# A change to a kernel

A Trainium2 kernel in Tile. Each change is traced through the code before it is run; then its result is given, and at the end why.

## The inputs

From the reference program:

~~~python
D_MODEL = 1024
BATCH = 1
SEQ = 256
DEPTH = 1
D_MIX = D_MODEL
D_SSM = D_MIX // 2
D_ATTN = D_MIX - D_SSM
SSM_GROUP = 16
N_SSM_GROUPS = D_SSM // SSM_GROUP
SSM_STATE = 64
DT_MIN = 1e-3
DT_MAX = 1e-1
HEAD_DIM = 64
N_HEADS = D_ATTN // HEAD_DIM
MOBA_BLOCK = 256
MOBA_TOPK = 3
Q_CHUNK = 16
D_FF = -(-8 * D_MODEL // (3 * 256)) * 256
RMS_EPS = 1e-6
kernel_name = "hybrid_s5_moba_block"
_first_inputs = setup_inputs
_narrow_inputs = setup_inputs
~~~

The reference program's inputs, by name, type and shape:

~~~text
x: float32 [1, 256, 1024]
g_pre_mix: float32 [1, 1024]
w_in: float32 [1, 1024, 2048]
ssm_a_re: float32 [1, 32, 64]
ssm_a_im: float32 [1, 32, 64]
ssm_log_dt: float32 [1, 32]
ssm_b_re: float32 [1, 32, 64, 16]
ssm_b_im: float32 [1, 32, 64, 16]
ssm_c_re: float32 [1, 32, 16, 64]
ssm_c_im: float32 [1, 32, 16, 64]
ssm_d: float32 [1, 32, 16]
w_glu: float32 [1, 512, 512]
b_glu: float32 [1, 512]
g_ssm_out: float32 [1, 512]
g_attn_out: float32 [1, 512]
w_out: float32 [1, 1024, 1024]
g_post_mix: float32 [1, 1024]
g_pre_ffn: float32 [1, 1024]
w_gate: float32 [1, 1024, 2816]
w_up: float32 [1, 1024, 2816]
w_down: float32 [1, 2816, 1024]
g_post_ffn: float32 [1, 1024]
~~~

## The kernel

This version passes the check below. Parts that the changes do not touch are left out, as marked.

~~~python
import math
from contextlib import ExitStack
import concourse.bass as bass
import concourse.tile as tile
from concourse import mybir
from concourse.masks import make_identity
from concourse._compat import with_exitstack
F32 = mybir.dt.float32
F32R = mybir.dt.float32r
I32 = mybir.dt.int32
AF = mybir.ActivationFunctionType
ALU = mybir.AluOpType
P = 128
D = 1024
DH = 512
S = 256
NT = 2
NK = D // P
# ... lines 19 to 21 left out
GP = 16
HG = GP // 2
T4 = 4
NC = S // T4
EPS = 1e-6
RND = 12582912.0
NEG = -1.0e30
N_LATE = 6
N_HELD = 2
# ... lines 31 to 42 stand in the diff
def _split_const(v, bits):
    parts = []
    for b in bits:
        q = 2.0 ** (b - math.floor(math.log2(abs(v))) - 1)
        parts.append(math.floor(v * q) / q)
# ... lines 48 to 59 left out
):
    nc = tc.nc
    const = ctx.enter_context(tc.tile_pool(name="const", bufs=1))
    act = ctx.enter_context(tc.tile_pool(name="act", bufs=1))
    work = ctx.enter_context(tc.tile_pool(name="work", bufs=2))
    small = ctx.enter_context(tc.tile_pool(name="small", bufs=2))
    psum = ctx.enter_context(tc.tile_pool(name="psum", bufs=8, space=bass.MemoryType.PSUM))
    ring = ctx.enter_context(tc.tile_pool(name="ring", bufs=1))
    mixer = ExitStack()
    attn = ctx.enter_context(tc.tile_pool(name="attn", bufs=1))
    ssm = mixer.enter_context(tc.tile_pool(name="ssm", bufs=1))
    engines = {"a": nc.scalar, "v": nc.vector, "p": nc.gpsimd}
    def on(key, usual):
        return engines[ENG.get(key, usual)]
    def cp(key, out, in_, usual="a"):
        e = engines.get(key) or on(key, usual)
        e.copy(out=out, in_=in_) if e is nc.scalar else e.tensor_copy(out=out, in_=in_)
    def scaled(key, out, in_, s, usual="a"):
        if on(key, usual) is nc.scalar:
            nc.scalar.activation(out=out, in_=in_, func=AF.Copy, scale=s)
        else:
            ts(out, in_, s, ALU.mult)
    def bank(name):
        return psum.tile([P, 512], F32, name=name, tag="b")
    def junk():
        return junk_pool[0].tile([P, DH], F32, name="junk", tag="k2" if junk_pool[0] is work else "junk",
                                 bufs=4 if junk_pool[0] is work else 1)
# ... lines 87 to 89 left out
    def k4(name, shape, dt=F32):
        return attn.tile(list(shape), dt, name=name, tag="k4", bufs=9)
    def tt(out, a, b, op, eng=None):
        return (eng or nc.vector).tensor_tensor(out=out, in0=a, in1=b, op=op)
    def stt(out, a, s, b, op0, op1):
        return nc.vector.scalar_tensor_tensor(out=out, in0=a, scalar=s, in1=b, op0=op0, op1=op1)
    def ts(out, a, s1, op0, s2=None, op1=ALU.bypass, eng=None):
        return (eng or nc.vector).tensor_scalar(out=out, in0=a, scalar1=s1, scalar2=s2, op0=op0, op1=op1)
    tiled = lambda w: w[0].rearrange("(kt p) n -> p kt n", p=P)
    w_in_v, w_glu_v, w_out_v, w_gate_v, w_up_v, w_down_v = map(tiled, (w_in, w_glu, w_out, w_gate, w_up, w_down))
    pieces = []
    for sec in (0, 1, 2, 3):
        for hk in range(2):
            pieces.append((w_in_v[:, 4 * hk:4 * hk + 4, 512 * sec:512 * (sec + 1)], 4))
    GLU = len(pieces)
    pieces.append((w_glu_v, 4))
    for kt in (4, 6, 0, 2):
        pieces.append((w_out_v[:, kt:kt + 2, :], 2))
    FFN = len(pieces)
    for g in range(NG):
        gs = slice(256 * g, 256 * (g + 1))
        pieces.append((w_gate_v[:, :, gs], 8))
        pieces.append((w_up_v[:, :, gs], 8))
        if g:
            pieces += [(w_down_v[:, 2 * d:2 * d + 2, :], 2) for d in ((0, 1) if g == 1 else (g,))]
    def split_out(key, hi, lo, src, eng=None):
        cp(key, hi, src)
# ... lines 117 to 123 stand in the diff
                if i > GLU + 2 and self.late is None:
                    return
                src, nk = pieces[i]
                ks = slice(h * nk // 2, (h + 1) * nk // 2)
                pool, n_raw = (ring, 3) if i < GLU + 3 or (2 * i + h) % 6 < 3 else (self.late, 3)
                raw = pool.tile([P, 1024], F32, name="raw", tag="raw", bufs=n_raw)
                for c, k in self.cuts(len(self.raw), nk // 2):
                    nc.sync.dma_start(out=raw[:, c].rearrange("p (k n) -> p k n", k=len(k)), in_=src[:, ks][:, k[0]:k[-1] + 1])
                self.raw.append(raw)
        def cuts(self, n, nk):
            m = nk if n < N_FINE else 1
            return [(slice(1024 * j // m, 1024 * (j + 1) // m), range(nk * j // m, nk * (j + 1) // m)) for j in range(m)]
        def conv(self, n):
            while self.converted < min(n, 2 * len(pieces)):
                i, h = divmod(self.converted, 2)
# ... lines 139 to 157 stand in the diff
        (ah, al), (bh, bl) = lhs, rhs
        nc.tensor.matmul(out=acc, lhsT=ah, rhs=bh, start=start, stop=False)
        nc.tensor.matmul(out=acc, lhsT=ah, rhs=bl, start=False, stop=False)
        nc.tensor.matmul(out=acc, lhsT=al, rhs=bh, start=False, stop=stop)
    x_v = x[0].rearrange("(t c j) d -> t j c d", t=NT, j=T4)
    out_v = out[0].rearrange("(t c j) d -> t j c d", t=NT, j=T4)
    x_sb = [act.tile([P, D], F32, name=f"x{t}") for t in range(NT)]
# ... lines 165 to 169 left out
    b_nat = ssm.tile([32, 2048], F32, name="b_nat", tag="k8", bufs=3)
    c_nat = ssm.tile([32, 2048], F32, name="c_nat", tag="k8", bufs=3)
# ... lines 172 to 200 left out
    def rsqrt_mean(parts, n, tag, scale=1.0):
        s, v, y, q = (small.tile([P, m], F32, name=nm, tag=tag + nm) for nm, m in (("ss", 2), ("rv", 1), ("ry", 1), ("rq", 1)))
        for i, a in enumerate(parts):
            if on(f"sq{tag}{i}", "a") is nc.scalar:
                nc.scalar.activation(out=junk(), in_=a, func=AF.Square, accum_out=s[:, i:i + 1])
# ... lines 206 to 221 stand in the diff
        ts(d, ident, r, ALU.mult, scale, ALU.mult)
        return d
    def transposed(key, src, t, dst, nkt, gain=None, diag=None):
        cols = slice(P * t, P * (t + 1))
        for k0 in range(0, nkt, 4):
            tp = bank("tp")
            for i in range(4):
                o, a = tp[:, P * i:P * (i + 1)], src[:, P * (k0 + i):P * (k0 + i + 1)]
                if diag is None:
# ... lines 231 to 245 stand in the diff
            tasks[name] = fn(*args)
            return fn
        return add
# ... lines 249 to 268 stand in the diff
        for i in range(N_WARM):
            nc.tensor.matmul(out=wp[:, 0:P], lhsT=ones, rhs=ones, start=True, stop=True)
            yield
    @task("x")
    def load_x():
        for t in range(NT):
            for j in range(T4):
                (nc.scalar if t else nc.sync).dma_start(out=x_sb[t][32 * j:32 * j + 32, :], in_=x_v[t, j])
            yield
    @task("lg")
# ... lines 279 to 281 left out
    @task("lp")
# ... lines 283 to 303 left out
    par = const.tile([P, 80], F32, name="par")
    a_ri = par[:, 0:32].rearrange("p (r g) -> p r g", r=2)
    a_re, a_im, l_dt, d_sk = (par[:, GP * i:GP * (i + 1)] for i in range(4))
    gain_pre, gain_ssm, gain_att = par[:, 64:72], par[:, 72:76], par[:, 76:80]
    id32 = ident[0:32, 0:32]
    @task("z")
    def blanks():
        for i, b in enumerate(blank):
            on(f"z{i}", "p").memset(b, 0.0)
            yield
    @task("par")
    def parameters():
        after("lp")
# ... lines 317 to 321 left out
        nc.vector.tensor_copy(out=par[:, 0:64], in_=gt[:, 0:64])
        yield
    @task("g2")
    def mixer_gains():
        nc.sync.dma_start(out=b_glu_sb, in_=b_glu.broadcast_to([P, DH]))
        nc.sync.dma_start(out=gains2[0:4, :], in_=rows(g_ssm_out))
        nc.sync.dma_start(out=gains2[4:8, :], in_=rows(g_attn_out))
        gt = bank("gt")
        nc.tensor.transpose(out=gt[:, 0:32], in_=gains2, identity=id32)
# ... lines 331 to 357 stand in the diff
    def project_u():
        u_ps.extend(bank("u_ps") for _ in range(NT))
        for hk in range(2):
            w = W.get(hk)
# ... lines 362 to 368 stand in the diff
    @task("r")
# ... lines 370 to 377 stand in the diff
            yield
    def sm(name, n=1, dt=F32, tag=None):
        return ssm.tile([P, GP] if n == 1 else [P, n, GP], dt, name=name, tag=tag or name)
    def exp_exact(out, src):
        a, m, k, r = (sm("exp_" + n) for n in "amkr")
# ... lines 383 to 396 stand in the diff
        tt(q1, a, wide(b[:, 0]), ALU.mult)
        tt(q2, a, wide(b[:, 1]), ALU.mult)
        tt(z[:, :, 0], q1[:, :, 0], q2[:, :, 1], ALU.subtract)
        tt(z[:, :, 1], q1[:, :, 1], q2[:, :, 0], ALU.add)
    dt, mag, ang, ard, rnd, red, ared = (sm(n) for n in ("dt", "mag", "ang", "ard", "rnd", "red", "ared"))
    trig = sm("trig", 2)
    mag4, fr, fh = sm("mag4"), sm("fr"), sm("fh")
    lam = ssm.tile([P, T4, 2, GP], F32, name="lam")
    cf = ssm.tile([P, T4, 2, GP], F32, name="cf")
    lam_in = sm("lam_in", T4)
    a_g, lam_g = sm("a_g", 2), sm("lam_g", 4)
    def regrouped(key, dst, src):
        for g in range(2):
            for a in range(2):
                cp(f"{key}{g}{a}", dst[64 * a:64 * (a + 1), :, g:GP:2], src[64 * g:64 * (g + 1), :, a:GP:2], "v")
    @task("ag")
    def regrouped_a():
        after("par")
        regrouped("ag", a_g, a_ri)
        yield
# ... lines 417 to 461 stand in the diff
    @task("fr")
    def frequencies():
        after("la")
        tt(mag4, mag, mag, ALU.mult)
        ts(fr, red, 0.5 / math.pi, ALU.mult)
        tt(mag4, mag4, mag4, ALU.mult)
        ts(fh, fr, 3072.0, ALU.add, 3072.0, ALU.subtract)
        tt(fr, fr, fh, ALU.subtract)
# ... lines 470 to 472 left out
    @task("bt")
    def transposed_b():
        after("lb")
# ... lines 476 to 481 left out
    @task("ct")
    def transposed_c():
        after("lc z")
# ... lines 485 to 498 stand in the diff
        after("u r")
# ... lines 500 to 505 stand in the diff
    @task("rr")
    def factors_row():
        after("r")
# ... lines 509 to 536 stand in the diff
        t1 = k2("bt", (P, HG // 2, T4, 2, 16))
        shp = [P, T4, HG, 16]
        order = lambda x: x.rearrange("p q j g h -> p j q g h")
        w_r, w_i = (cf[:, :, n, gs].unsqueeze(3).broadcast_to(shp) for n in range(2))
# ... lines 541 to 547 stand in the diff
            tp = bank("tp")
# ... lines 549 to 558 stand in the diff
        kp = bank("kp")
        for i in range(HG // 2):
            g0 = HG * hf + 2 * i
# ... lines 562 to 564 left out
                                 start=(i == 0 and n == 0), stop=(i == HG // 2 - 1 and n == 1))
            yield
        kv = kp[:, 0:32 * HG].rearrange("p (q g a h) -> p g q a h", a=2, g=2, h=16)
# ... lines 568 to 574 stand in the diff
        after("par")
        last = slice(P - 32, P)
        diag_d.append(k2("diag_d", (P, GP, 32))[last])
        tt(diag_d[0], ident[last, last].unsqueeze(1).broadcast_to([32, GP, 32]),
           d_sk[last].unsqueeze(2).broadcast_to([32, GP, 32]), ALU.mult, on("dd", "p"))
        yield
    @task("tf")
    def toeplitz_rest():
        after("dd to0 to1")
        last = slice(P - 32, P)
        tt(toep[last, :, T4 - 1], toep[last, :, T4 - 1], diag_d.pop(), ALU.add, on("tf", "p"))
# ... lines 586 to 588 left out
    qk = ssm.tile([P, 2, 4, S], F32, name="qk", tag="k8", bufs=3)
    def project_t(sec):
        after("xt")
        acc = [bank("qk_ps") for _ in range(2)]
        for hk in range(2):
            w = W.get(2 + 2 * sec + hk)
# ... lines 595 to 611 left out
    def project_v():
        after("xt r")
        v_ps = [bank("v_ps") for _ in range(NT)]
        for hk in range(2):
            w = W.get(6 + hk)
            for t in range(NT):
                for i in range(4):
                    k = 4 * hk + i
                    mm3(v_ps[t], x_pair(k, t), w[i], k == 0, k == NK - 1)
                    yield
        v_sb.append(k4("v_sb", (P, NT, NH, HD)))
        for t in range(NT):
            scaled(f"v{t}", v_sb[0][:, t], v_ps[t].rearrange("p (h d) -> p h d", h=NH), r_tok[t])
# ... lines 625 to 628 left out
    @task("ph")
    def phases():
        after("fr")
        sph = k4("sph", (P, 3, GP, 2, 8))
        sa, sb, sc = (sph[:, i] for i in range(3))
# ... lines 634 to 657 stand in the diff
    def ssm_states(hf):
        after(f"ut bm{hf} ph")
        if not st:
            st.update({n: k4(n, (P, GP, NC)) for n in ("yr", "yi", "t1", "t2")})
        gs = slice(HG * hf, HG * (hf + 1))
        yr, yi, t1, t2 = (st[n][:, gs] for n in ("yr", "yi", "t1", "t2"))
        flat = lambda t: t.rearrange("p g c -> p (g c)")
        sp = [bank("s_ps") for _ in range(2)]
        for i in range(HG):
            for s, bm in zip(sp, (bm_r, bm_i)):
                nc.tensor.matmul(out=s[:, NC * i:NC * (i + 1)], lhsT=bm[:, HG * hf + i],
                                 rhs=u_t[:, :, HG * hf + i, :], start=(i == 0), stop=(i == HG - 1))
            if i % 2:
# ... lines 671 to 693 stand in the diff
        after(f"ss{hf} om tf")
        if not z_act:
            z_act.append(k4("z_act", (P, NT, GP, 32)))
        gs = slice(HG * hf, HG * (hf + 1))
        yp = bank("yp")
        for i in range(HG):
            gp = HG * hf + i
            o = yp[:, NC * i:NC * (i + 1)]
            nc.tensor.matmul(out=o, lhsT=toep[:, gp].rearrange("p i h -> p (i h)"), rhs=u_t[:, :, gp, :],
                             start=(i == 0), stop=False)
            for n, (cm, xx) in enumerate(((cm_r, st["t1"]), (cm_i, st["t2"]))):
                nc.tensor.matmul(out=o[:, 1:], lhsT=cm[:, gp].rearrange("p k g h -> p (k g h)"),
# ... lines 706 to 711 stand in the diff
    mask = const.tile([P, 2 * P], F32, name="mask")
    @task("mk")
    def causal_mask():
# ... lines 715 to 721 left out
    mx = [small.tile([P, NH], F32, name="mx") for _ in range(NT)]
    sums = [small.tile([P, NH], F32, name="sums") for _ in range(NT)]
    sc_sb = {}
    def scores(n, t, h0, nh):
        after("q k mk r")
        nk = P * (t + 1)
        sc = sc_sb[n] = k4("sc", (P, nh, nk))
        sp = [bank("sp") for _ in range(2)]
        for i in range(nh):
            h = h0 + i
            rw = slice(HD * (h % 2), HD * (h % 2 + 1))
            nc.tensor.matmul(out=sp[h % 2][:, nk * (i // 2):nk * (i // 2 + 1)],
                             lhsT=qk[rw, 0, h // 2, P * t:P * (t + 1)], rhs=qk[rw, 1, h // 2, 0:nk],
                             start=(i < 2), stop=(i >= nh - 2))
        yield
        for i in range(nh):
            h = h0 + i
# ... lines 739 to 744 stand in the diff
    def exponents(n, t, h0, nh):
        after(f"sc{n}")
        sc = sc_sb[n]
        for i in range(nh):
# ... lines 749 to 764 stand in the diff
        sc = sc_sb.pop(n)
        if h0 == 0:
            av[t] = bank("av")
        pt = k4("pt", (P, nh, t + 1, P))
        for n in range(2):
            tp = bank("tp")
# ... lines 771 to 776 stand in the diff
            h = h0 + i
            for kt in range(t + 1):
# ... lines 779 to 781 left out
    def attended(t):
        after("wt1 wt2 g2" if t else "wt0 g2")
        nc.vector.reciprocal(out=sums[t], in_=sums[t])
# ... lines 785 to 792 stand in the diff
        y_sb[t] = k2("y")
        nc.vector.transpose(out=y_sb[t], in_=z_act[0][:, t].rearrange("p g c -> p (g c)"))
# ... lines 795 to 802 stand in the diff
        if not w_glu_parts:
            w_glu_parts.extend(W.get(GLU))
# ... lines 805 to 820 stand in the diff
        after(f"nm{t}" if half else f"at{t}")
        if half not in w_o:
            w_o[half] = W.get(GLU + 1 + 2 * half) + W.get(GLU + 2 + 2 * half)
        w = w_o[half]
        cols = slice(P * t, P * (t + 1))
        for n in range(2):
            first = acc[t][n] is None
            if first:
                acc[t][n] = bank("o_ps")
            for i in range(4):
# ... lines 831 to 837 stand in the diff
        for g in (g_post_mix, g_pre_ffn, g_post_ffn):
            row = k4("g_row", (P, D))
            nc.sync.dma_start(out=row, in_=g.broadcast_to([P, D]))
            g_rows.append(row)
        yield
    pools = {}
    @task("close")
    def mixer_done():
        after("so0 so1 sc0 sc1 sc2")
        mixer.close()
# ... lines 848 to 873 stand in the diff
            hx.extend([k4("hx", (P, 4, S), F32R) for _ in range(2)] for _ in range(2))
        xg = k4("xg", (P, D))
        halves = [slice(DH * n, DH * (n + 1)) for n in range(2)]
        diag = None
# ... lines 878 to 892 stand in the diff
                mm3(gu[:, S * n:S * (n + 1)], tuple(p[:, P * b:P * (b + 1)] for p in w[k]),
                    tuple(a[:, k % 4] for a in hx[k // 4]), n == 0 and k == 0, n == 1 and k == NK - 1)
    def gate_up_by_token(gu, t, pair):
        for n, w in enumerate(pair):
# ... lines 897 to 902 stand in the diff
        tt(f, f, gu[:, S:], ALU.mult)
        return f
    def parts(f, place=None, eng=None):
        fh, fl = place or (pools["ffn"].tile([P, S], F32R, name=m, tag=m, bufs=4) for m in ("fh", "fl"))
        split_out("fh", fh, fl, f, eng)
        return fh, fl
    def down(f, w, t, first, last, halves=(0, 1)):
        cols = slice(P * t, P * (t + 1))
        for n in halves:
            mm3(acc[t][n], tuple(a[:, cols] for a in f), tuple(p[:, DH * n:DH * (n + 1)] for p in w), first, last)
    first_w, ft = {}, {}
    def first_groups(t, g):
        after(f"hx{t}")
# ... lines 916 to 924 stand in the diff
            nc.tensor.transpose(out=ft[g][:, S * b + P * t:S * b + P * (t + 1)],
                                in_=f[:, P * b:P * (b + 1)], identity=ident)
        yield
    for hf in range(2):
        task(f"bm{hf}", hf)(input_matrices)
        task(f"to{hf}", hf)(toeplitz)
        task(f"ss{hf}", hf)(ssm_states)
        task(f"so{hf}", hf)(ssm_out)
        task("qk"[hf], hf)(project_t)
# ... lines 934 to 937 left out
    for t in range(NT):
        task(f"at{t}", t)(attended)
        task(f"yt{t}", t)(mixer_output)
        task(f"gl{t}", t)(gate)
        task(f"nm{t}", t)(gated_norm)
        for i in range(2):
            task(f"po{i}{t}", i, t)(project_out)
            task(f"ff{t}{i}", t, i)(first_groups)
        task(f"re{t}", t)(mixed)
        task(f"hx{t}", t)(ffn_input)
    run(ORDER)
    assert finished == set(tasks), set(tasks) - finished
    dbg("mix_hi", mix[0].bitcast(F32)); dbg("mix_lo", mix[1].bitcast(F32))
    dbg("x1", x_sb[0])
    acc = [[bank("f_ps") for _ in range(2)] for _ in range(NT)]
    late = []
    for g in range(2):
        w = W.get(FFN + 4 + g)
        late += [(parts(ft[g][:, S * b:S * (b + 1)]), w[b], g == 0 and b == 0) for b in range(2)]
    for g in range(2, NG):
        W.conv(2 * (FFN + 3 * g + 6))
        wg, wu, wd = (W.get(FFN + 3 * g + i) for i in range(3))
        held = k4("held", (P, 2, 2, S), F32R) if g >= NG - N_HELD else None
        for b in range(2):
            gu = bank("gu")
            gate_up(gu, b, (wg, wu))
            while late and g < NG - N_HELD:
                f, w, first = late.pop(0)
                for t in range(NT):
                    down(f, w, t, first, False)
            place = (held[:, b, 0], held[:, b, 1]) if held is not None else None
            late.append((parts(gated_linear(gu), place, on("fl", "v")), wd[b], False))
    for t in range(NT):
        for n in range(2):
# ... lines 972 to 978 stand in the diff
def kernel(**inputs):
    import numpy as _np
    import concourse.bacc as _bacc
    import concourse.tile as _tile
    from concourse import mybir as _mybir
    from concourse.bass_utils import run_bass_kernel_spmd as _run
    nc = _bacc.Bacc("TRN2", target_bir_lowering=False, num_devices=1)
    arrays, args = {}, []
    for name in _INS:
        a = _np.ascontiguousarray(inputs[name])
        arrays[f"in_{name}_dram"] = a
        args.append(nc.dram_tensor(f"in_{name}_dram", a.shape, _mybir.dt.from_np(a.dtype), kind="ExternalInput").ap())
    args.append(nc.dram_tensor("out_0_dram", (1, S, D), F32, kind="ExternalOutput").ap())
# ... lines 992 to 995 left out
~~~

## The check

Each version is built for the chip and then run in the instruction-level simulator with its race detector on. The run must end, and the outputs must be finite and agree with the reference within bounds. A version can fail by a data race, a semaphore race, a deadlock, NaN or inf, wrong values, a read of memory that it has not written, or a refusal by the build. The simulator fills memory that was never written with NaN and refuses most reads of bytes that still belong to an earlier tile. Tile gives a tile its slot at its first write; tiles of one tag take their slots in the order in which the code first writes them, while other ready work may be reordered; a deadlock over slots is found when the kernel is built. The race detector takes semaphore waits and drains, with what follows from them, as order. Queue order serves between TensorE's matmuls and transposes, except in the row-tile case below; on another engine it does not order a compute instruction's write after an earlier compute instruction's read, whatever the distance. It also counts as data races, when nothing orders them, two engines on one PSUM bank and 32-partition quadrant, reads included; two matmuls from different row tiles of one tiling mode into one bank and quadrant; and two Pool instructions in which different Q7 cores both read or both write the same 16 partitions, the cores being counted from each operand's start partition. A wait on an engine's compute instruction covers its earlier compute instructions. Most reads of SBUF or PSUM bytes last written under another tensor's name are refused, padding included.

## Change 1, to the kernel above

~~~diff
--- before.py
+++ after.py
@@ -31,12 +31,12 @@
 N_WARM = 11
 N_FINE = 3
 ORDER = """
-wm x:1 lp lg x lw z:2 par la:1 la xt:2 z xt cv:10 r u:2 cv:9 lc mk lb u:5 bt ct:1 cv:3 rr q:19 ag cf u q:1 fr k:1 ph
-k:16 ct bm0 k om dd q:3 to0 q:2 ut bm1 ss0 q v:4 to1 tf ss1 sc1 sc0 v so0:1 g2 sc2 ex0 wt0:2 so0 so1 ex2 wt0 ex1
-wt1:2 yt0 wt1 wt2:2 at0 gr gl0 yt1 wt2 po00 nm0 close po10 at1 cv gl1 po01:1 nm1 po01 po11:2 re0 hx0 po11 cv:13 re1
-ff01:1 ff00:1 hx1 ff01 ff00 ff11 ff10
+wm x:1 lp lg x lw z:2 par xt:1 xt:2 z xt u:16 la r xs lc mk lb u cv:3 lo:3 ag bt ct fr ph rr cv:1 lo:1 q:16 cf2 cv:2 lo:2 q bm0:6 ut
+cv:2 lo:2 k:16 bm0 cf3 om dd cv:2 lo:2 k to0 bm1 ss0 cv:2 lo:2 v:16 cv:1 lo:1 v to1 tf ss1 sc1 sc0 cv lo so0 g2 sc2 ex0 wt0 so1 ex2 wt0 ex1
+wt1 yt0 wt2 cv:1 lo:1 at0 gr gl0 yt1 cv:2 lo:2 po00 nm0 close po10 at1 gl1 po01 nm1 po11 re0 hx0 cv:3 lo:3 cv:3 lo:3 re1
+ff01 ff00 hx1 ff11 ff10
 """
-ON_POOL = set()
+PLAIN = (0, 1)
 ON_DVE = {(10, 0), (10, 1), (15, 0)}
 ENG = {"fm11": "p", "ma00": "v", "ma01": "v", "ma10": "v", "ma11": "v", "ms01": "v", "na0": "v", "na1": "v",
        "ns0": "v", "sqr00": "v", "sqrx1": "v", "xt1": "v", "z1": "v", "z2": "v"}
@@ -117,7 +117,7 @@
         tt(lo, src, hi.bitcast(F32), ALU.subtract, eng)
     class Weights:
         def __init__(self):
-            self.ready, self.raw, self.converted, self.late = {}, [], 0, None
+            self.ready, self.raw, self.converted, self.late, self.lows = {}, [], 0, None, []
         def load(self, n):
             while len(self.raw) < min(n, 2 * len(pieces)):
                 i, h = divmod(len(self.raw), 2)
@@ -139,19 +139,28 @@
                 self.load(self.converted + 1)
                 if self.converted >= len(self.raw):
                     return
-                nk = pieces[i][1] // 2
-                m = 2 * (i - GLU - 1) + h
-                pool, n_w = (ring, 5) if m < 4 or m % 11 in (0, 1, 2, 3, 10) else (self.late, N_LATE)
-                hi, lo = (pool.tile([P, 1024], F32R, name=m, tag=m, bufs=n_w) for m in ("w_hi", "w_lo"))
-                eng = nc.gpsimd if (i, h) in ON_POOL else nc.vector
-                for c, _ in self.cuts(self.converted, nk):
-                    split_out("v" if (i, h) in ON_DVE else "a", hi[:, c], lo[:, c], self.raw[self.converted][:, c], eng)
-                hi, lo = (w.rearrange("p (k n) -> p k n", k=nk) for w in (hi, lo))
-                self.ready.setdefault(i, []).extend((hi[:, k], lo[:, k]) for k in range(nk))
+                nk, raw = pieces[i][1] // 2, self.raw[self.converted]
+                if i in PLAIN:
+                    self.ready.setdefault(i, []).extend(raw.rearrange("p (k n) -> p k n", k=nk)[:, k] for k in range(nk))
+                else:
+                    m = 2 * (i - GLU - 1) + h
+                    pool, n_w = (ring, 5) if m < 4 or m % 11 in (0, 1, 2, 3, 10) else (self.late, N_LATE)
+                    hi, lo = (pool.tile([P, 1024], F32R, name=m, tag=m, bufs=n_w) for m in ("w_hi", "w_lo"))
+                    for c, _ in self.cuts(self.converted, nk):
+                        cp("v" if (i, h) in ON_DVE else "a", hi[:, c], raw[:, c])
+                        self.lows.append((i, lo[:, c], raw[:, c], hi[:, c]))
+                    hi, lo = (w.rearrange("p (k n) -> p k n", k=nk) for w in (hi, lo))
+                    self.ready.setdefault(i, []).extend((hi[:, k], lo[:, k]) for k in range(nk))
                 self.raw[self.converted] = None
                 self.converted += 1
+        def low(self, n):
+            for _ in range(min(n, len(self.lows))):
+                _, lo, raw, hi = self.lows.pop(0)
+                tt(lo, raw, hi.bitcast(F32), ALU.subtract)
         def get(self, i, ahead=0):
             self.conv(2 * (i + 1 + ahead))
+            while self.lows and self.lows[0][0] <= i:
+                self.low(1)
             return self.ready.pop(i)
     W = Weights()
     def mm3(acc, lhs, rhs, start, stop):
@@ -206,16 +215,24 @@
             else:
                 nc.vector.tensor_tensor_reduce(out=junk(), in0=a, in1=a, scale=1.0, scalar=0.0, op0=ALU.mult,
                                                op1=ALU.add, accum_out=s[:, i:i + 1])
+            yield
         if len(parts) == 2:
             stt(v, s[:, 0:1], n * EPS, s[:, 1:2], ALU.add, ALU.add)
         else:
             ts(v, s[:, 0:1], n * EPS, ALU.add)
+        yield
         ts(y.bitcast(I32), v.bitcast(I32), -0.5, ALU.mult, float(0x5F3759DF), ALU.add)
+        yield
         stt(q, y, v, y, ALU.mult, ALU.mult)
+        yield
         stt(q, q, -10.0 / 3.0, q, ALU.add, ALU.mult)
+        yield
         stt(y, q, 5.0, y, ALU.add, ALU.mult)
+        yield
         stt(q, y, v, y, ALU.mult, ALU.mult)
+        yield
         stt(y, q, -64.0 / 3.0, y, ALU.add, ALU.mult)
+        yield
         return y, scale * math.sqrt(n) * -27.0 / 1024.0
     def diagonal(r, scale):
         d = small.tile([P, P], F32, name="dg", tag="dg")
@@ -231,15 +248,22 @@
                     nc.tensor.transpose(out=o, in_=a, identity=ident)
                 else:
                     nc.tensor.matmul(out=o, lhsT=a, rhs=diag, start=(i == 0), stop=(i == 3))
+            yield
             if gain is None:
-                split_out(key, dst[0][:, k0:k0 + 4, cols], dst[1][:, k0:k0 + 4, cols], tp.rearrange("p (k t) -> p k t", k=4))
+                hi, lo, v = dst[0][:, k0:k0 + 4, cols], dst[1][:, k0:k0 + 4, cols], tp.rearrange("p (k t) -> p k t", k=4)
+                cp(key, hi, v)
+                yield
+                tt(lo, v, hi.bitcast(F32), ALU.subtract)
+                yield
                 continue
             for i in range(4):
                 g = gain[:, k0 + i:k0 + i + 1]
                 hi, lo = (d[:, k0 + i, cols] for d in dst)
                 v = tp[:, P * i:P * (i + 1)]
                 scaled(f"{key}{i}", hi, v, g)
+                yield
                 stt(lo, v, g, hi.bitcast(F32), ALU.mult, ALU.subtract)
+                yield
     tasks, finished = {}, set()
     def task(name, *args):
         def add(fn):
@@ -249,20 +273,39 @@
     def after(names):
         missing = [n for n in names.split() if n not in finished]
         assert not missing, missing
+    traced, last = [0], {}
+    pinned = (nc.tensor.engine, nc.vector.engine, nc.scalar.engine)
+    def pin(each=True):
+        ins = nc.cur_bb.bb.instructions
+        for i in ins[traced[0]:]:
+            if i.engine in pinned:
+                if i.engine in last:
+                    tc.add_manual_dep(i, last[i.engine], mybir.DependencyInfo(
+                        mybir.DependencyClass.NoSync, mybir.DependencyReason.DATA), reason="order")
+                if each:
+                    last[i.engine] = i.name
+        traced[0] = len(ins)
     def run(order):
         for entry in order.split():
             name, _, n = entry.partition(":")
             if name == "cv":
                 W.conv(W.converted + int(n or 1))
+                pin()
+                continue
+            if name == "lo":
+                W.low(int(n or 1))
+                pin()
                 continue
             if name == "lw":
                 W.load(len(W.raw) + int(n or 1))
+                pin()
                 continue
             for _ in range(int(n or 1000)):
                 if name in finished:
                     break
                 if next(tasks[name], tasks) is tasks:
                     finished.add(name)
+                pin()
     @task("wm")
     def warm_up():
         wp = bank("wp")
@@ -331,27 +374,36 @@
         nc.vector.tensor_copy(out=par[:, 72:80], in_=gt[:, 0:8])
         yield
     xt = [act.tile([P, NK, S], F32R, name=m, tag=m) for m in ("xt_hi", "xt_lo")]
-    have = set()
+    have, xf = set(), []
     @task("xt")
     def transposed_x():
         after("lg x")
         gt = bank("gt")
         nc.tensor.transpose(out=gt[:, 0:32], in_=gains, identity=id32)
         nc.vector.tensor_copy(out=gain_pre, in_=gt[:, 0:8])
+        yield
         tps = [bank("tp") for _ in range(NK // 2)]
+        xf.extend(k4("xf", (P, 4, S)) for _ in range(2))
         for t in range(NT):
             for k in range(NK):
                 nc.tensor.transpose(out=tps[k // 2][:, S * (k % 2) + P * t:S * (k % 2) + P * (t + 1)],
                                     in_=x_sb[t][:, P * k:P * (k + 1)], identity=ident)
             yield
         for k in range(NK):
-            g, v = gain_pre[:, k:k + 1], tps[k // 2][:, S * (k % 2):S * (k % 2 + 1)]
-            scaled(f"xt{k}", xt[0][:, k], v, g)
-            stt(xt[1][:, k], v, g, xt[0][:, k].bitcast(F32), ALU.mult, ALU.subtract)
+            scaled(f"xt{k}", xf[k // 4][:, k % 4], tps[k // 2][:, S * (k % 2):S * (k % 2 + 1)], gain_pre[:, k:k + 1])
             have.add(k)
             yield
+    @task("xs")
+    def split_x():
+        after("xt")
+        for h in range(2):
+            ks = slice(4 * h, 4 * h + 4)
+            cp(f"xs{h}", xt[0][:, ks], xf[h])
+            yield
+            tt(xt[1][:, ks], xf[h], xt[0][:, ks].bitcast(F32), ALU.subtract)
+            yield
     def x_pair(k, t):
-        assert k in have
+        assert "xs" in finished
         return tuple(a[:, k, P * t:P * (t + 1)] for a in xt)
     u_ps = []
     @task("u")
@@ -362,7 +414,9 @@
             for i in range(4):
                 for t in range(NT):
                     k = 4 * hk + i
-                    mm3(u_ps[t], x_pair(k, t), w[i], k == 0, k == NK - 1)
+                    assert k in have
+                    nc.tensor.matmul(out=u_ps[t], lhsT=xf[k // 4][:, k % 4, P * t:P * (t + 1)], rhs=w[i],
+                                     start=k == 0, stop=k == NK - 1)
                     yield
     r_tok, q_scale = [], []
     SC = HD ** -0.5
@@ -370,8 +424,9 @@
     def token_factors():
         after("x")
         for t in range(NT):
-            r, c = rsqrt_mean([x_sb[t][:, DH * n:DH * (n + 1)] for n in range(2)], D, "r0")
+            r, c = yield from rsqrt_mean([x_sb[t][:, DH * n:DH * (n + 1)] for n in range(2)], D, "r0")
             ts(r, r, c, ALU.mult)
+            yield
             r_tok.append(r)
             q_scale.append(small.tile([P, 1], F32, name="q_scale"))
             ts(q_scale[t], r, SC, ALU.mult)
@@ -383,14 +438,20 @@
         e = sm("exp_e", dt=I32)
         ts(a, src, -87.0, ALU.max, 88.0, ALU.min)
         ts(m, a, 1.0 / math.log(2.0), ALU.mult, RND + 127.0, ALU.add)
+        yield
         ts(k, m, RND + 127.0, ALU.subtract)
         ts(e, m.bitcast(I32), 23, ALU.logical_shift_left)
+        yield
         stt(r, k, -LN2[0], a, ALU.mult, ALU.add)
         stt(r, k, -LN2[1], r, ALU.mult, ALU.add)
         ts(a, r, 1.0 / 5040.0, ALU.mult)
+        yield
         for c in (720.0, 120.0, 24.0, 6.0, 2.0, 1.0):
             stt(a, a, 1.0 / c, r, ALU.add, ALU.mult)
+            if c in (120.0, 6.0):
+                yield
         stt(out, a, 1.0, e.bitcast(F32), ALU.add, ALU.mult)
+        yield
     def cmul(z, a, b, n):
         q1, q2 = (ssm.tile([P, n, 2, GP], F32, name=m, tag=m) for m in ("q1", "q2"))
         wide = lambda c: c.unsqueeze(1).unsqueeze(1).broadcast_to([P, n, 2, GP])
@@ -417,45 +478,57 @@
     @task("la")
     def eigenvalues():
         after("par")
-        exp_exact(dt, l_dt)
+        yield from exp_exact(dt, l_dt)
         tt(ang, a_im, dt, ALU.mult)
         ts(rnd, ang, 0.5 / math.pi, ALU.mult, RND, ALU.add)
         ts(rnd, rnd, RND, ALU.subtract)
+        yield
         stt(red, rnd, -TWO_PI[0], ang, ALU.mult, ALU.add)
         stt(red, rnd, -TWO_PI[1], red, ALU.mult, ALU.add)
         stt(red, rnd, -TWO_PI[2], red, ALU.mult, ALU.add)
+        yield
         ts(red, red, -3.1415925, ALU.max, 3.1415925, ALU.min)
         stt(ared, red, -1.0, red, ALU.mult, ALU.max)
+        yield
         nc.scalar.activation(out=trig[:, 1], in_=red, func=AF.Sin)
         nc.scalar.activation(out=trig[:, 0], in_=ared, func=AF.Sin, scale=-1.0, bias=half_pi)
         yield
         tt(ard, a_re, dt, ALU.mult)
-        exp_exact(mag, ard)
+        yield from exp_exact(mag, ard)
         tt(lam[:, 0], trig, mag.unsqueeze(1).broadcast_to([P, 2, GP]), ALU.mult)
         yield
-    @task("cf")
+    @task("cf2")
     def coefficients():
         after("la")
         after("ag")
         cmul(lam[:, 1:2], lam[:, 0:1], lam[:, 0], 1)
+        yield
         regrouped("lg", lam_g, lam[:, 0:2].rearrange("p k r g -> p (k r) g"))
+        yield
         l_re, l_im, a_re, a_im = lam_g[:, 0], lam_g[:, 1], a_g[:, 0], a_g[:, 1]
         sq, nr, den = sm("sq", 2), sm("nr"), sm("den")
         z1, z2 = sm("z1", 2), sm("z2", 2)
         tt(sq, a_g, a_g, ALU.mult)
         tt(den, sq[:, 0], sq[:, 1], ALU.add)
         nc.vector.reciprocal(out=den, in_=den)
+        yield
         ts(nr, l_re, -1.0, ALU.add)
         tt(z1[:, 1], l_im, a_re, ALU.mult)
         tt(z2[:, 0], l_im, a_im, ALU.mult)
         tt(z1[:, 0], nr, a_re, ALU.mult)
         tt(z2[:, 1], nr, a_im, ALU.mult)
+        yield
         tt(z1[:, 0], z1[:, 0], z2[:, 0], ALU.add)
         tt(z1[:, 1], z1[:, 1], z2[:, 1], ALU.subtract)
         tt(cf[:, 3], z1, den.unsqueeze(1).broadcast_to([P, 2, GP]), ALU.mult)
+        yield
         cmul(cf[:, 2:3], cf[:, 3:4], lam_g[:, 0:2], 1)
+        yield
         cmul(cf[:, 0:2], cf[:, 2:4], lam_g[:, 2:4], 2)
         yield
+    @task("cf3")
+    def powers():
+        after("cf2")
         cmul(lam[:, 2:4], lam[:, 0:2], lam[:, 1], 2)
         ts(lam_in, lam[:, :, 1], -1.0, ALU.mult)
         yield
@@ -485,14 +558,16 @@
         ps = bank("c_ps")
         for h in range(16):
             nc.tensor.transpose(out=ps[:, 32 * h:32 * h + 32], in_=c_nat[:, P * h:P * (h + 1)], identity=id32)
+        yield
         cp("c_sb", c_sb, ps.rearrange("p (h r g) -> p r g h", h=16, r=2))
         yield
         for g in range(2):
             for a in range(2):
                 rows, src = slice(64 * a, 64 * (a + 1)), c_sb[64 * g:64 * (g + 1), :, a:GP:2]
                 cp(f"c{g}{a}", c_0[rows, 0, g:GP:2, a], src[:, 0])
+                yield
                 scaled(f"d{g}{a}", c_0[rows, 1, g:GP:2, a], src[:, 1], -1.0)
-        yield
+                yield
     u_t = ssm.tile([P, NT, GP, 32], F32, name="u_t")
     @task("ut")
     def transposed_u():
@@ -500,6 +575,7 @@
         for t in range(NT):
             u_n = k2("u_n")
             scaled(f"un{t}", u_n, u_ps[t], r_tok[t])
+            yield
             nc.vector.transpose(out=u_t[:, t].rearrange("p g c -> p (g c)"), in_=u_n)
             yield
     r_row = ssm.tile([P, S], F32, name="r_row")
@@ -509,28 +585,32 @@
         rp = bank("rp")
         for t in range(NT):
             nc.tensor.transpose(out=rp[:, P * t:P * (t + 1)], in_=r_tok[t].broadcast_to([P, P]), identity=ident)
+            yield
         cp("rr", r_row, rp[:, 0:S])
         yield
     @task("om")
     def output_matrices():
-        after("cf ct")
+        after("cf2 cf3 ct")
         shp = [P, T4, GP, 16]
         t1, t2 = k4("ct", shp), k4("ct", shp)
         l_r, l_i = (w.unsqueeze(3).broadcast_to(shp) for w in (lam[:, :, 0], lam_in))
         c_r, c_i = (c_sb[:, n].unsqueeze(1).broadcast_to(shp) for n in range(2))
         for m, (w1, w2, cm, op) in enumerate(((l_r, l_i, cm_r, ALU.add), (l_i, l_r, cm_i, ALU.subtract))):
             tt(t1, c_r, w1, ALU.mult)
+            yield
             tt(t2, c_i, w2, ALU.mult)
+            yield
             tt(t1, t1, t2, op)
+            yield
             for g in range(2):
                 hs = slice(64 * g, 64 * (g + 1))
                 cp(f"om{m}{g}", cm[hs, :, :, g, :].rearrange("p g j h -> p j g h"), t1[hs])
-            yield
+                yield
     bm_r = ssm.tile([P, GP, P], F32, name="bm_r", tag="k8", bufs=3)
     bm_i = ssm.tile([P, GP, P], F32, name="bm_i", tag="k8", bufs=3)
     in_b = {}
     def input_matrices(hf):
-        assert "cf" in finished or next(tasks["cf"], 1) is None
+        assert "cf2" in finished
         after("bt")
         gs = slice(HG * hf, HG * (hf + 1))
         b = in_b[hf] = k4("in_b", (P, 2, HG // 2, T4, 2, 16))
@@ -541,7 +621,9 @@
         m_r, m_i = (nat_t["b"][:, n, gs].unsqueeze(1).broadcast_to(shp) for n in range(2))
         for n, (w1, w2, op) in enumerate(((w_r, w_i, ALU.subtract), (w_i, w_r, ALU.add))):
             tt(order(b[:, n]), m_r, w1, ALU.mult)
+            yield
             tt(order(t1), m_i, w2, ALU.mult)
+            yield
             tt(b[:, n], b[:, n], t1, op, on(f"bs{hf}{n}", "v"))
             yield
         for n, dst in enumerate((bm_r, bm_i)):
@@ -549,10 +631,11 @@
             for i in range(HG // 2):
                 nc.tensor.transpose(out=tp[:, P * i:P * (i + 1)], in_=b[:, n, i].rearrange("p j g h -> p (j g h)"),
                                     identity=ident)
+            yield
             for g in range(2):
                 scaled(f"bm{hf}{n}{g}", dst[:, gs, 64 * g:64 * (g + 1)], tp.rearrange("p (b q) -> p b q", q=64),
                        own[:, g:g + 1])
-            yield
+                yield
     def toeplitz(hf):
         after(f"ct bm{hf}")
         b = in_b.pop(hf)
@@ -568,7 +651,7 @@
         to = toep[:, HG * hf:HG * (hf + 1), T4 - 1].rearrange("p (q a) (g h) -> p g q a h", g=2, a=2)
         for g in range(2):
             scaled(f"to{hf}{g}", to[:, g], kv[:, g], own[:, g:g + 1])
-        yield
+            yield
     diag_d = []
     @task("dd")
     def skip_diagonal():
@@ -634,24 +717,33 @@
         nb = n_f.unsqueeze(1).broadcast_to([P, GP, 2, 8])
         wide = lambda a: a.unsqueeze(2).unsqueeze(3).broadcast_to([P, GP, 2, 8])
         tt(sa, nb, wide(fh), ALU.mult)
+        yield
         tt(sb, nb, wide(fr), ALU.mult)
+        yield
         tt(sc, sa, sb, ALU.add)
+        yield
         ts(sc, sc, RND, ALU.add, RND, ALU.subtract)
+        yield
         tt(sa, sa, sc, ALU.subtract)
+        yield
         tt(sa, sa, sb, ALU.add)
         yield
         shp = [P, GP, 8, 8]
         pha, phb = (k4(n, (P, GP, NC)) for n in ("pha", "phb"))
         tt(pha.rearrange("p g (a b) -> p g a b", a=8), sa[:, :, 0].unsqueeze(3).broadcast_to(shp),
            sa[:, :, 1].unsqueeze(2).broadcast_to(shp), ALU.add, on("pha", "v"))
+        yield
         ts(phb, pha, RND, ALU.add, RND, ALU.subtract)
+        yield
         tt(pha, pha, phb, ALU.subtract, on("phs", "v"))
         yield
         cp("decay", decay, mag4.unsqueeze(2).broadcast_to([P, GP, NC]))
         nc.gpsimd.memset(decay[:, :, 0:1], 0.0)
         yield
         nc.scalar.activation(out=rot_s, in_=pha, func=AF.Sin, scale=2.0 * math.pi * (1.0 - 1e-7))
+        yield
         nc.scalar.activation(out=phb, in_=pha, func=AF.Abs)
+        yield
         nc.scalar.activation(out=rot_c, in_=phb, func=AF.Sin, scale=-2.0 * math.pi, bias=half_pi)
         yield
     st = {}
@@ -671,23 +763,28 @@
                 yield
         s_r, s_i = (s.rearrange("p (g c) -> p g c", c=NC) for s in sp)
         rc, rs = rot_c[:, gs], rot_s[:, gs]
-        tt(yr, s_r, rc, ALU.mult)
-        tt(t1, s_i, rs, ALU.mult)
-        tt(yi, s_i, rc, ALU.mult)
-        tt(t2, s_r, rs, ALU.mult)
-        yield
-        tt(yr, yr, t1, ALU.add, on(f"s{hf}6", "v"))
-        tt(yi, yi, t2, ALU.subtract, on(f"s{hf}7", "v"))
+        for o, p, q in ((yr, s_r, rc), (t1, s_i, rs), (yi, s_i, rc), (t2, s_r, rs)):
+            tt(o, p, q, ALU.mult)
+            yield
+        tt(yr, yr, t1, ALU.add)
+        yield
+        tt(yi, yi, t2, ALU.subtract)
+        yield
         for y in (yr, yi):
             nc.vector.tensor_tensor_scan(out=flat(y), data0=flat(decay[:, gs]), data1=flat(y), initial=0.0,
                                          op0=ALU.mult, op1=ALU.add)
-        yield
-        tt(t1, yr, rc, ALU.mult, on(f"s{hf}0", "v"))
-        tt(t2, yi, rs, ALU.mult, on(f"s{hf}1", "v"))
-        tt(yi, yi, rc, ALU.mult, on(f"s{hf}2", "v"))
-        tt(t1, t1, t2, ALU.subtract, on(f"s{hf}3", "v"))
-        tt(t2, yr, rs, ALU.mult, on(f"s{hf}4", "v"))
-        tt(t2, t2, yi, ALU.add, on(f"s{hf}5", "v"))
+            yield
+        tt(t1, yr, rc, ALU.mult)
+        yield
+        tt(t2, yi, rs, ALU.mult)
+        yield
+        tt(yi, yi, rc, ALU.mult)
+        yield
+        tt(t1, t1, t2, ALU.subtract)
+        yield
+        tt(t2, yr, rs, ALU.mult)
+        yield
+        tt(t2, t2, yi, ALU.add)
         yield
     z_act = []
     def ssm_out(hf):
@@ -706,6 +803,7 @@
                                  rhs=xx[:, gp, 0:NC - 1], start=False, stop=(i == HG - 1 and n == 1))
             if i % 2:
                 yield
+        yield
         nc.scalar.activation(out=z_act[0][:, :, gs, :].rearrange("p t g c -> p g t c"),
                              in_=yp.rearrange("p (g t c) -> p g t c", g=HG, t=NT), func=AF.Gelu_apprx_tanh)
         yield
@@ -739,6 +837,7 @@
             nc.vector.tensor_tensor_reduce(out=sc[:, i], in0=sp[h % 2][:, nk * (i // 2):nk * (i // 2 + 1)],
                                            in1=mask[:, 2 * P - nk:], scale=1.0, scalar=-3.0e38,
                                            op0=ALU.add, op1=ALU.max, accum_out=mx[t][:, h:h + 1])
+            yield
         hs = slice(h0, h0 + nh)
         ts(mx[t][:, hs], mx[t][:, hs], r_tok[t], ALU.mult, -SC, ALU.mult)
         yield
@@ -749,16 +848,18 @@
             h = h0 + i
             nc.scalar.activation(out=sc[:, i], in_=sc[:, i], func=AF.Exp, scale=q_scale[t],
                                  bias=mx[t][:, h:h + 1], accum_out=sums[t][:, h:h + 1])
-        yield
+            yield
     mix = []
     def into_mix(y, t, k0, gain, n, scale, tag):
         after("u q k v")
         if not mix:
             mix.extend(act.tile([P, NK, S], F32R, name=m, tag=m) for m in ("xt_hi", "xt_lo"))
-        r, c = rsqrt_mean([y], n, "r" + tag, scale)
+        r, c = yield from rsqrt_mean([y], n, "r" + tag, scale)
         ts(r, r, c, ALU.mult)
+        yield
         scaled(f"n{tag}{t}", y, y, r)
-        transposed("m" + tag + str(t), y, t, [m[:, k0:k0 + 4] for m in mix], 4, gain)
+        yield
+        yield from transposed("m" + tag + str(t), y, t, [m[:, k0:k0 + 4] for m in mix], 4, gain)
     av = {}
     def weighted(n, t, h0, nh):
         after(f"ex{n} v")
@@ -771,6 +872,7 @@
             for i in range(4):
                 hh, kt = nh // 2 * n + i // (t + 1), i % (t + 1)
                 nc.tensor.transpose(out=tp[:, P * i:P * (i + 1)], in_=sc[:, hh, P * kt:P * (kt + 1)], identity=ident)
+            yield
             cp(f"pt{t}{n}", pt[:, nh // 2 * n:nh // 2 * (n + 1)].rearrange("p h k q -> p (h k q)"), tp)
             yield
         for i in range(nh):
@@ -785,8 +887,8 @@
         at = k2("at", (P, NH, HD))
         tt(at, av.pop(t).rearrange("p (h d) -> p h d", h=NH), sums[t].unsqueeze(2).broadcast_to([P, NH, HD]), ALU.mult)
         dbg(f"at{t}", at)
-        into_mix(at.rearrange("p h d -> p (h d)"), t, 4, gain_att, DH, 1.0, "a")
-        yield
+        yield
+        yield from into_mix(at.rearrange("p h d -> p (h d)"), t, 4, gain_att, DH, 1.0, "a")
     y_sb, yt, gated = {}, [], {}
     def mixer_output(t):
         after("so0 so1")
@@ -795,8 +897,8 @@
         dbg(f"y{t}", y_sb[t])
         if not yt:
             yt.extend(k4(m, (P, 4, S), F32R) for m in ("yt_hi", "yt_lo"))
-        transposed(f"yt{t}", y_sb[t], t, yt, 4)
-        yield
+        yield
+        yield from transposed(f"yt{t}", y_sb[t], t, yt, 4)
     w_glu_parts = []
     def gate(t):
         after(f"yt{t} g2")
@@ -805,16 +907,18 @@
         zp = bank("zp")
         for k in range(4):
             mm3(zp, tuple(a[:, k, P * t:P * (t + 1)] for a in yt), w_glu_parts[k], k == 0, k == 3)
+            yield
         zs = k2("zs")
         tt(zs, zp, b_glu_sb, ALU.add)
+        yield
         nc.scalar.activation(out=zs, in_=zs, func=AF.Tanh, scale=0.5)
+        yield
         stt(zs, zs, 1.0, y_sb[t], ALU.add, ALU.mult)
         gated[t] = zs
         yield
     def gated_norm(t):
         after(f"gl{t}")
-        into_mix(gated.pop(t), t, 0, gain_ssm, 4.0 * DH, 0.5, "s")
-        yield
+        yield from into_mix(gated.pop(t), t, 0, gain_ssm, 4.0 * DH, 0.5, "s")
     acc = [[None, None] for _ in range(NT)]
     w_o = {}
     def project_out(half, t):
@@ -831,7 +935,7 @@
                 k = 4 * (1 - half) + i
                 mm3(acc[t][n], tuple(m[:, k, cols] for m in mix), tuple(p[:, DH * n:DH * (n + 1)] for p in w[i]),
                     first and i == 0, half == 1 and i == 3)
-            yield
+                yield
     g_rows = []
     @task("gr")
     def gain_rows():
@@ -848,26 +952,27 @@
         pools["ffn"] = junk_pool[0] = W.late = ctx.enter_context(tc.tile_pool(name="ffn", bufs=1))
         yield
     def residual(t, gain, tag, store=False):
-        r, c = rsqrt_mean(acc[t], D, "r" + tag)
+        r, c = yield from rsqrt_mean(acc[t], D, "r" + tag)
         ms = []
         for n in range(2):
             ms.append(k2("m"))
             if on(f"{tag}m{t}{n}", "v") is nc.vector:
                 stt(ms[n], acc[t][n], c, gain[:, DH * n:DH * (n + 1)], ALU.mult, ALU.mult)
+                yield
             else:
                 nc.scalar.mul(out=ms[n], in_=acc[t][n], mul=c)
                 tt(ms[n], ms[n], gain[:, DH * n:DH * (n + 1)], ALU.mult, nc.gpsimd)
         for n in range(2):
             ns = slice(DH * n, DH * (n + 1))
             stt(x_sb[t][:, ns], ms[n], r, x_sb[t][:, ns], ALU.mult, ALU.add)
+            yield
             if store:
                 for j in range(T4):
                     (nc.scalar if j % 2 else nc.sync).dma_start(out=out_v[t, j][:, ns], in_=x_sb[t][32 * j:32 * j + 32, ns])
     hx = []
     def mixed(t):
         after(f"po0{t} po1{t} gr close")
-        residual(t, g_rows[0], "m")
-        yield
+        yield from residual(t, g_rows[0], "m")
     def ffn_input(t):
         after(f"re{t}")
         if not hx:
@@ -878,15 +983,19 @@
         if t == 0:
             for n, ns in enumerate(halves):
                 tt(xg[:, ns], x_sb[t][:, ns], g_rows[1][:, ns], ALU.mult, on(f"xg{t}{n}", "v"))
-            diag = diagonal(*rsqrt_mean([x_sb[t][:, ns] for ns in halves], D, "rx"))
+                yield
+            r, c = yield from rsqrt_mean([x_sb[t][:, ns] for ns in halves], D, "rx")
+            diag = diagonal(r, c)
+            yield
         else:
-            r, c = rsqrt_mean([x_sb[t][:, ns] for ns in halves], D, "rx")
+            r, c = yield from rsqrt_mean([x_sb[t][:, ns] for ns in halves], D, "rx")
             ts(r, r, c, ALU.mult)
+            yield
             for ns in halves:
                 stt(xg[:, ns], x_sb[t][:, ns], r, g_rows[1][:, ns], ALU.mult, ALU.mult)
+                yield
         for n in range(2):
-            transposed(f"hx{t}{n}", xg[:, DH * n:DH * (n + 1)], t, hx[n], 4, None, diag)
-        yield
+            yield from transposed(f"hx{t}{n}", xg[:, DH * n:DH * (n + 1)], t, hx[n], 4, None, diag)
     def gate_up(gu, b, pair):
         for n, w in enumerate(pair):
             for k in range(NK):
@@ -897,6 +1006,7 @@
             for k in range(NK):
                 mm3(gu[:, S * n:S * (n + 1)], tuple(a[:, k % 4, P * t:P * (t + 1)] for a in hx[k // 4]), w[k],
                     n == 0 and k == 0, n == 1 and k == NK - 1)
+                yield
     def gated_linear(gu):
         f = pools["ffn"].tile([P, S], F32, name="f", bufs=2)
         nc.scalar.activation(out=f, in_=gu[:, 0:S], func=AF.Silu)
@@ -916,9 +1026,12 @@
         if g not in first_w:
             first_w[g] = W.get(FFN + 2 * g), W.get(FFN + 2 * g + 1)
         gu = bank("gu")
-        gate_up_by_token(gu, t, first_w[g])
-        yield
-        f = gated_linear(gu)
+        yield from gate_up_by_token(gu, t, first_w[g])
+        f = pools["ffn"].tile([P, S], F32, name="f", bufs=2)
+        nc.scalar.activation(out=f, in_=gu[:, 0:S], func=AF.Silu)
+        yield
+        tt(f, f, gu[:, S:], ALU.mult)
+        yield
         if g not in ft:
             ft[g] = bank("ft")
         for b in range(2):
@@ -972,7 +1085,9 @@
             for i, (f, w, first) in enumerate(late):
                 down(f, w, t, first, i == len(late) - 1, (n,))
     for t in range(NT):
-        residual(t, g_rows[2], "f", True)
+        for _ in residual(t, g_rows[2], "f", True):
+            pass
+    pin(False)
 _INS = ['x', 'g_pre_mix', 'w_in', 'ssm_a_re', 'ssm_a_im', 'ssm_log_dt', 'ssm_b_re', 'ssm_b_im',
         'ssm_c_re', 'ssm_c_im', 'ssm_d', 'w_glu', 'b_glu', 'g_ssm_out', 'g_attn_out', 'w_out',
         'g_post_mix', 'g_pre_ffn', 'w_gate', 'w_up', 'w_down', 'g_post_ffn']
~~~

### Trace

**Step 1. Inventory, in diff order.**
- ORDER is rewritten, with `lo`, `xs`, `cf2` and `cf3` added. `ON_POOL` goes and `PLAIN = (0, 1)` comes.
- `Weights`: plain pieces hand out raw F32 halves. Others emit the `w_hi` copy in `conv` and queue the `w_lo` subtract in `lows`. `low` and `get` drain that queue. Tags: `raw` (3 ring slots), `w_hi` and `w_lo` (5 ring slots each).
- `rsqrt_mean`, `transposed`, `exp_exact` and `residual` become generators.
- `pin` chains TensorE, VectorE and ScalarE instructions in traced order.
- `xt` writes two F32 `xf` tiles (tag `k4`), and `xs` splits them into `xt`. `u` uses F32 matmuls.
- `cf` is split in two. Many yields are added. `s{hf}*` engine keys are dropped.
- The tail drains `residual`, then calls `pin(False)`.

**Step 2. Do all tasks run, with their `after` lists met?** `xt` follows `lg x`, and `u:16` follows all eight `have` entries. `xs` precedes `v`, whose `x_pair` holds `assert "xs" in finished`. `cf2` follows `la` and `ag`, `om` follows `cf3`, and `bm0:6` follows `cf2`. `to0` and `to1` follow their `bm`, and `tf` follows `dd to0 to1`. `close` follows the three `sc` and two `so` tasks. `ff11 ff10` follow `hx1`. No printed assert fires.

**Step 3. Are the generators consumed?** `into_mix`, `attended`, `gated_norm`, `mixed` and `ffn_input` use `yield from`. `token_factors` takes `r, c = yield from rsqrt_mean(...)`, so the return value arrives. `gated_linear` stays an ordinary function for the tail. The final `for _ in residual(...)` exhausts its generator. These close on the printed calls.

**Step 4. The F32 product.** `lhsT=xf[k // 4][:, k % 4, P * t:P * (t + 1)]` is [128,128] F32. `rhs=w[i]` is a [128,512] F32 view of `raw`. The output is [128,512] F32, 2048 bytes, which is one bank. Both operands are F32 in SBUF. The `xf` tiles are written over k = 0..7 before `u` runs. Legal shapes, written bytes.

**Step 5. `raw` slots.** `lw` loads half 0. `W.get(0)` hands out halves 0 and 1, and `W.get(1)` hands out 2 and 3. Half 3 takes half 0's slot, whose readers (hk = 0 matmuls) were all traced before. `cv:3` takes halves 4, 5, 6, whose three raws stay live until `lo:3`, and 3 slots suffice. Each half from 3 upward has one cut, so `lo:n` matches `cv:n`. No shortage arises here.

**Step 6. What does `pin` do?** For each instruction on a pinned engine it calls `tc.add_manual_dep(i, last[i.engine], ...)` with NoSync and then sets `last[i.engine] = i.name`. Within `run`, TensorE therefore executes exactly in traced order, and so do ScalarE and VectorE. In the earlier version ready work could overtake a stalled instruction. After this change, a slot whose last reader is traced later on a pinned engine cannot be freed early. Question: does any tag need more live tiles at a traced point than it has slots?

**Step 7. Count conversions.** `u` converts 0–3, `cv:3` 4–6 and `cv:1` half 7. `cv:2` before the second `q` gives 8, 9, and the one after `ut` gives 10, 11. The one after `dd` gives 12, 13, and the one after `ss0` gives 14, 15. `cv:1` gives 16, and the bare `cv` after `sc0` gives 17. `cv:1` after `wt2` gives 18, and `cv:2` after `yt1` gives 19, 20. Around `v:16` the live set starts as 12–15. `project_v` yields 2 × 2 × 4 = 16 times in its matmul loops, so all its matmuls are traced before half 16 is converted. That point is fine.

**Step 8. `w_hi` at `po00`.** GLU = 8, so halves 16, 17 are the `w_glu` piece. Halves 18, 19 are piece 9 and 20, 21 are piece 10. The pool choice is `m = 2 * (i - GLU - 1) + h` with `m < 4` giving the ring: m = -2, -1, 0, 1, 2, 3. All six are in the ring with `n_w` = 5.
Readers:
- 16, 17: `w_glu_parts.extend(W.get(GLU))` is kept in a list and read by `gl0` and again by `gl1`.
- 18–21: `w_o[0] = W.get(9) + W.get(10)`, read by `po00` and again by `po01`.

ORDER has `gl0 yt1 cv:2 lo:2 po00 nm0 close po10 at1 gl1 po01`. On entering `po00`, halves 16–20 fill all five slots. `W.get(10)` calls `conv(22)`, which must write half 21, a sixth tile.

**Step 9. Can any of the five be free?** Halves 16 and 17 are released only after `gl1`'s `mm3(zp, ..., w_glu_parts[k], ...)`. Halves 18, 19 and 20 are released only after `po01`. All those matmuls are traced after `po00` on TensorE. `po00` at i = 3 reads `w[3]`, which is half 21, so it waits for the ScalarE copy `cp("a", hi[:, c], raw[:, c])`. That copy waits for a slot, the slot waits for `gl1`'s matmuls, and the pin chain holds those behind `po00`'s. The cycle is closed.

**Step 10. Why did the former version escape?** It also traced `po00` before `gl1` and also needed six halves. There, nothing tied `gl1`'s matmuls behind `po00`'s stalled ones: they need `yt1`, `g2` and a `zp` bank. They could overtake and release half 16. The new edges remove that freedom. Swapping the direction of the manual edge would not help, since it would contradict data dependences.

**Step 11. Remaining places.** The cycle needs no `k4` or PSUM shortage. The `k4` tag's total is not formed here. The tail uses `pin(False)`, which only places instructions after the last pinned ones.

**Step 12. Weighing.** The one fault found holds on every schedule: six live `w_hi` tiles in five slots, with the releasing matmuls pinned behind the waiting one. It should be met while the kernel is built, when the scheduler finds nothing that can be issued. The forecast is a deadlock over slots.

Verdict before the run: it deadlocks (chance of passing: 6 in 100).

### Result

The version deadlocked.

~~~text
DeadlockException: Deadlock detected!
Tile raw_1555 (needed by I-1556, InstDMACopy from kernel.py::131) is waiting for a slot of tag 'raw' (without tag= or offset=, a tile's tag is its name) of pool 'ffn' (bufs=3); all of that tag's slots are held by raw_1312, raw_1317, raw_1550.
Tile w_hi_1250 (needed by I-1252, InstTensorCopy from kernel.py::76) is waiting for a slot of tag 'w_hi' (without tag= or offset=, a tile's tag is its name) of pool 'ring' (bufs=5); all of that tag's slots are held by w_hi_1167, w_hi_1238, w_hi_1243, w_hi_910, w_hi_998.
Tile raw_1545 (needed by I-1546, InstDMACopy from kernel.py::131) is waiting for a slot of tag 'raw' (without tag= or offset=, a tile's tag is its name) of pool 'ring' (bufs=3); all of that tag's slots are held by raw_1248, raw_1324, raw_1329.
If the tiles on a line above must be live at the same time, raise bufs= for their tag or give some of them another tag.
  line 1107, in kernel: with _tile.TileContext(nc, schedule_with_timeline_sim=True) as tc:
~~~

## Trying a fix

Steps 8 and 9 found it: `w_hi_1250`, half 21, waits in `ring` (bufs=5) behind `w_hi_910`, `w_hi_998`, `w_hi_1167`, `w_hi_1238` and `w_hi_1243`, halves 16 to 20. The repair must trace `gl1` before `po00`; both `raw` lines follow from the stall.

~~~diff
--- before.py
+++ after.py
@@ -34,5 +34,5 @@
 wm x:1 lp lg x lw z:2 par xt:1 xt:2 z xt u:16 la r xs lc mk lb u cv:3 lo:3 ag bt ct fr ph rr cv:1 lo:1 q:16 cf2 cv:2 lo:2 q bm0:6 ut
 cv:2 lo:2 k:16 bm0 cf3 om dd cv:2 lo:2 k to0 bm1 ss0 cv:2 lo:2 v:16 cv:1 lo:1 v to1 tf ss1 sc1 sc0 cv lo so0 g2 sc2 ex0 wt0 so1 ex2 wt0 ex1
-wt1 yt0 wt2 cv:1 lo:1 at0 gr gl0 yt1 cv:2 lo:2 po00 nm0 close po10 at1 gl1 po01 nm1 po11 re0 hx0 cv:3 lo:3 cv:3 lo:3 re1
+wt1 yt0 wt2 cv:1 lo:1 at0 gr gl0 yt1 gl1 cv:2 lo:2 po00 nm0 close po10 at1 po01 nm1 po11 re0 hx0 cv:3 lo:3 cv:3 lo:3 re1
 ff01 ff00 hx1 ff11 ff10
 """
~~~

With `gl1` before `po00`, the last readers of halves 16 and 17 stand ahead on TensorE, so half 21 gets a slot. Later halves fit: 28 to 32 fill the ring exactly. `gated[1]` lives longer, but the count reaches three tiles, likely of tag `k2`, against four slots. The remaining risk is a later `k4` or PSUM shortage, or a race, that the deadlock hid. Chance of passing: 77 in 100.

The patched version passed the check.

The pass confirms that the slot cycle is gone and that no `k4` or PSUM shortage, nor a race, was hidden behind it. The patched version was not run on a chip. The patch cures the fault. It gives up tracing `gl1` late: `po00` now stands behind it in the pinned order. "The repair must trace `gl1` before `po00`" is too strong: to break this cycle, `gl1`'s matmuls need only be traced before `po00`'s first read of half 21, and a sixth slot in `ring` for `w_hi` and `w_lo`, space allowing, is another place to mend.

## Why change 1 failed

A tile cannot take a slot until the last reader of an earlier holder is done. That reader must not be ordered behind an instruction that needs the new tile. Here `tc.add_manual_dep(i, last[i.engine], ...)` makes traced order binding on TensorE, so ORDER decides whether the slot can be released. Before the change `po00` was also traced before `gl1`, but without pins `gl1` could overtake and free its slots.

On a chip. The build stops while the instructions are being ordered, so no program exists and nothing reaches a chip.

The trace in hindsight. The forecast was right, by the true cause. Steps 8 and 9 decided it.

Step 9 is false in one detail: "it waits for the ScalarE copy `cp("a", hi[:, c], raw[:, c])`". `(10, 1)` is in `ON_DVE`, so the copy is on VectorE. The cycle stands, because it runs through TensorE's pins.

Step 10's account of how the earlier version escaped is an inference, but that version's pass supports it: it too needed six halves in five slots before `po00` could finish, and the nearest release was `gl1`'s. Step 11 left the `k4` total open; the patched version passes with that tag's slots unchanged, so they suffice.

To carry over. When a change pins engines to traced order, count for each tag the tiles still awaiting a later-traced reader at every new request, including tiles cached in lists for a second use. If the count exceeds `bufs`, see whether some releasing reader can still run: it must not be ordered, by pins or by data, behind the extra tile's first write or anything that waits for it. It may be traced later than that write if nothing orders it behind. If every releasing reader is so ordered, trace one earlier, drop the edge that holds it, or give the tag another slot.
